# A change to a kernel

A Trainium2 kernel in Tile for eight cores. Each change is traced through the code before it is run; then its result is given, and at the end why.

## The inputs

From the reference program:

~~~python
D_MODEL = 1024
BATCH = 1
SEQ = 256
DEPTH = 2
N_A_LAYERS = DEPTH // 2
N_B_LAYERS = DEPTH - N_A_LAYERS
CONV_WIDTH = 3
FFN_HIDDEN = -(-8 * D_MODEL // (3 * 256)) * 256
N_HEADS = 16
N_KV_GROUPS = 4
HEADS_PER_GROUP = N_HEADS // N_KV_GROUPS
HEAD_DIM = 64
L_CMP = 32
D_CMP = 16
L_SLC = 64
N_SEL = 16
WINDOW = 512
CMP_HIDDEN = 256
Q_BLOCK = 64
N_KV_SETS = 6
RMS_EPS = 1e-5
NEG_INF = -1e30
FORCE_BONUS = 1e4
kernel_name = "yoco_shortconv_nsa_hybrid"
_drawn_inputs = setup_float32
def setup_float32(seed: int = 0) -> dict:
    key = jax.random.key(0)
    ks = jax.random.split(key, 24)
    def w(k, shape, fan_in):
        return jax.random.normal(k, shape, jnp.float32) * (fan_in ** -0.5)
    def gain(k, shape):
        return 1.0 + 0.02 * jax.random.normal(k, shape, jnp.float32)
    D, F = D_MODEL, FFN_HIDDEN
    kv_w = N_KV_GROUPS * HEAD_DIM
    qg_w = N_HEADS * HEAD_DIM + 3 * N_HEADS
    return {
        "x": jax.random.normal(ks[0], (BATCH, SEQ, D), jnp.float32),
        "a_norm": gain(ks[1], (N_A_LAYERS, D)),
        "a_w_in": w(ks[2], (N_A_LAYERS, D, 3 * D), D),
        "a_conv": w(ks[3], (N_A_LAYERS, CONV_WIDTH, D), CONV_WIDTH),
        "a_w_out": w(ks[4], (N_A_LAYERS, D, D), D),
        "kv_norm": gain(ks[5], (D,)),
        "w_kv": w(ks[6], (D, N_KV_SETS * kv_w), D),
        "cmp_pe_k": 0.02 * jax.random.normal(ks[7], (L_CMP, HEAD_DIM), jnp.float32),
        "cmp_w1_k": w(ks[8], (L_CMP * HEAD_DIM, CMP_HIDDEN), L_CMP * HEAD_DIM),
        "cmp_w2_k": w(ks[9], (CMP_HIDDEN, HEAD_DIM), CMP_HIDDEN),
        "cmp_pe_v": 0.02 * jax.random.normal(ks[10], (L_CMP, HEAD_DIM), jnp.float32),
        "cmp_w1_v": w(ks[11], (L_CMP * HEAD_DIM, CMP_HIDDEN), L_CMP * HEAD_DIM),
        "cmp_w2_v": w(ks[12], (CMP_HIDDEN, HEAD_DIM), CMP_HIDDEN),
        "b_norm": gain(ks[13], (N_B_LAYERS, D)),
        "b_w_qg": w(ks[14], (N_B_LAYERS, D, qg_w), D),
        "b_w_o": w(ks[15], (N_B_LAYERS, N_HEADS * HEAD_DIM, D), N_HEADS * HEAD_DIM),
        "f_norm": gain(ks[16], (DEPTH, D)),
        "f_w_gu": w(ks[17], (DEPTH, D, 2 * F), D),
        "f_w_down": w(ks[18], (DEPTH, F, D), F),
        "final_norm": gain(ks[19], (D,)),
    }
def setup_float32(seed=0):
    import zlib
    import numpy as np
    out = dict(_drawn_inputs(seed))
    spreads = {}
    factors = {'kv_norm': 8.0,
     'cmp_pe_k': 26.177,
     'cmp_pe_v': 64.0,
     'b_norm': 8.0,
     'f_norm': 3.616,
     'final_norm': 8.043}
    for name, (base, spread) in spreads.items():
        noise = np.random.default_rng([zlib.crc32(name.encode()), seed]).standard_normal(out[name].shape)
        drawn = base * np.exp(spread * noise) if base else spread * noise
        out[name] = __import__('jax').numpy.asarray(drawn.astype(out[name].dtype))
    for name, factor in factors.items():
        out[name] = (out[name] * factor).astype(out[name].dtype)
    return out
def setup_inputs():
    return {k: jnp.asarray(v).astype(jnp.bfloat16) for k, v in setup_float32(0).items()}
~~~

## The kernel

This version passes the check below.

~~~python
from contextlib import ExitStack
import numpy as np
import ml_dtypes
from concourse import mybir
import concourse.bass as bass
F32 = mybir.dt.float32
F16 = mybir.dt.float16
BF = mybir.dt.bfloat16
I32 = mybir.dt.int32
AF = mybir.ActivationFunctionType
ALU = mybir.AluOpType
AX = mybir.AxisListType
ALL8 = ("core_a", "core_b", "hbm")
T = 128
FH = 352
def input_shard_spec():
    return {
        "a_conv": (None, None, ALL8),
        "a_w_out": (None, None, ALL8),
        "kv_norm": (ALL8,),
        "w_kv": (ALL8, None),
        "cmp_pe_k": ("hbm", None),
        "cmp_pe_v": ("hbm", None),
        "cmp_w1_k": ("hbm", None),
        "cmp_w1_v": ("hbm", None),
        "b_norm": (None, ALL8),
        "b_w_qg": (None, ALL8, None),
        "b_w_o": (None, None, ALL8),
        "f_norm": (None, ALL8),
        "f_w_down": (None, ALL8, None),
    }
def _consts(nc):
    eye = np.eye(128)
    c16 = np.zeros((128, 240), np.float16)
    p = np.arange(128)
    c16[p, 48 + p % 16] = 1
    c16[p, 112 + 64 * (p // 16 % 2) + 16 * (p // 32) + p % 16] = 1
    mask = np.where(np.arange(128)[None, :] <= np.arange(128)[:, None], 0.0, -1e30)
    t = np.arange(256)
    vis = np.where((np.arange(15) * 16 + 31)[None, :] <= t[:, None], 0.0, -1e30)
    cm = vis.reshape(2, 128, 15).transpose(1, 0, 2).reshape(128, 30)
    rv = (np.arange(128) >= 31).astype(np.float64)[:, None]
    cbf = np.concatenate([mask, cm, rv], 1).astype(ml_dtypes.bfloat16)
    slopes = 2.0 ** (-8.0 * np.arange(1, 17) / 16)
    hi = slopes.astype(np.float16)
    lo = (slopes - hi.astype(np.float64)).astype(np.float16)
    qa = np.zeros((2, 8, 2, 256), np.float16)
    for c in range(8):
        for hd in range(2):
            qa[0, c, hd] = hi[2 * c + hd]
            qa[1, c, hd] = lo[2 * c + hd]
    pos = np.arange(256)
    cen = np.arange(15) * 16 + 15.5
    ka = np.concatenate([pos, pos, cen])[None].repeat(2, 0).astype(np.float16)
    return (nc.inline_tensor(eye.astype(ml_dtypes.bfloat16), name="k_eye"), nc.inline_tensor(c16, name="k_c16"),
            nc.inline_tensor(cbf, name="k_cbf"),
            nc.inline_tensor(qa.reshape(2, 8, 512), name="k_qa"), nc.inline_tensor(ka, name="k_ka"))
def kernel(tc, ins, outs):
    nc = tc.nc
    V, S, G, PE, SY = nc.vector, nc.scalar, nc.gpsimd, nc.tensor, nc.sync
    out = outs[0]
    pid = nc.sync.partition_id()
    pidv = nc.vector.partition_id()
    pidg = nc.gpsimd.partition_id()
    parv, parg, pair = pidv % 2, pidg % 2, (pidg // 2) * 2
    deye, d16, dbf, dqa, dka = _consts(nc)
    H = range(2)
    with tc.sbuf_pool(name="w", bufs=1) as wp, tc.sbuf_pool(name="wk", bufs=2) as wk, \
            tc.psum_pool(name="mm", bufs=5) as pm, tc.psum_pool(name="tp", bufs=2) as pt, \
            tc.psum_pool(name="wm", bufs=1) as pw, \
            tc.manual_schedule():
        def mm(name="mm"):
            return pm.tile([128, 512], F32, name=name, tag="mm")
        def tp(name="tp"):
            return pt.tile([128, 1024], F16, name=name, tag="tp")
        def sb(name, shape, dt=F16):
            return wp.tile(shape, dt, name=name)
        def tmp(name, shape, dt=F32):
            return wk.tile(shape, dt, name=name, tag=name)
        def bt(ap, shape):
            return ap.unsqueeze(len(ap.shape)).to_broadcast(shape)
        flight = []
        def dep(i, on):
            tc.add_manual_dep(i.ins, on.ins.name, mybir.DependencyInfo(
                mybir.DependencyClass.Sync, mybir.DependencyReason.DATA), reason="load window")
        def load(out_, in_, gated=True, after=None):
            i = SY.dma_start(out=out_, in_=in_)
            if after is not None:
                dep(i, after)
            if gated:
                if len(flight) >= 6:
                    tc.add_manual_dep(i.ins, flight[-6].ins.name, mybir.DependencyInfo(
                        mybir.DependencyClass.Sync, mybir.DependencyReason.DATA), reason="bounded queue")
                flight.append(i)
            return i
        xt = [sb(f"xt{h}", [128, 1024], BF) for h in H]
        eyeb = sb("eyeb", [128, 128], BF)
        ga8 = sb("ga8", [8, 128], BF)
        gst = sb("gst", [4, 128], BF)
        identbf = eyeb[:]
        SY.dma_start(out=xt[0][:], in_=ins["x"][0, 0:T, :])
        S.dma_start(out=eyeb[:], in_=deye[:, :])
        G.dma_start(out=ga8[:], in_=ins["a_norm"][0].rearrange("(j p) -> j p", p=128))
        S.dma_start(out=xt[1][:], in_=ins["x"][0, T:2 * T, :])
        gcv = sb("gcv", [3, 128], BF)
        dumb = sb("dumb", [128, 512], BF)
        V.memset(dumb[:], 0.0)
        ones32 = sb("ones32", [128, 128], F32)
        V.memset(ones32[:], 1.0)
        onesb = sb("onesb", [128, 1], BF)
        V.memset(onesb[:], 1.0)
        kvr = sb("kvr", [128, 2, 8, 16])
        vt = [sb(f"vt{h}", [128, 2, 65]) for h in H]
        vc = sb("vc", [15, 65])
        for t in vt:
            G.memset(t[:, :, 64:65], 1.0)
        G.memset(vc[:, 64:65], 1.0)
        idle = pw.tile([128, 512], F32, name="idle")
        epst = sb("epst", [128, 1], F32)
        V.memset(epst[:], 1e-5)
        def preload(func):
            t = tmp("tbl", [128, 1])
            S.activation(out=t[:], in_=ones32[:, 0:1], func=func)
        preload(AF.Sqrt)
        def warm(n, cols=512):
            for _ in range(n):
                PE.matmul(idle[:, 0:cols], dumb[:, 0:128], dumb[:, 0:cols], start=True, stop=True)
        wview = ins["a_w_in"][0].rearrange("(k p) (t c) -> p k t c", p=128, t=3)
        win = [sb(f"win{t}", [128, 8, 128], BF) for t in range(3)]
        def load_win(t):
            for k in (0, 4):
                load(win[t][:, k:k + 4, :], wview[:, k:k + 4, t, bass.ds(pid * 128, 128)])
        load_win(1)
        load_win(2)
        G.dma_start(out=gcv[:], in_=ins["a_conv"][0])
        G.dma_start(out=gst[0:2, :], in_=ins["f_norm"][:, :])
        G.dma_start(out=gst[2:3, :], in_=ins["kv_norm"][:].unsqueeze(0))
        G.dma_start(out=gst[3:4, :], in_=ins["b_norm"][:, :])
        load_win(0)
        pe = [sb(f"pe{i}", [8, 128], BF) for i in range(2)]
        c16 = sb("c16", [128, 240])
        id16 = sb("id16", [128, 128])
        ident16 = id16[:]
        xown = sb("xown", [128, 2, 128], BF)
        wout = sb("wout", [128, 8, 128], BF)
        load(wout[:], ins["a_w_out"][0].rearrange("(p j) c -> p j c", j=8))
        wgu = [sb(f"wgu{l}", [128, 8, 2, FH], BF) for l in range(2)]
        wdn = [sb(f"wdn{l}", [128, 3, 1024], BF) for l in range(2)]
        def load_gu(l, which=range(8), after=None):
            gv = ins["f_w_gu"][l].rearrange("(k p) (t c) -> p k t c", p=128, t=2)
            for w in which:
                t, k0 = w // 4, 2 * (w % 4)
                load(wgu[l][:, k0:k0 + 2, t, :], gv[:, k0:k0 + 2, t, bass.ds(pid * FH, FH)], after=after)
        def load_dn(l, after=None):
            for k in range(2):
                load(wdn[l][:, k, :], ins["f_w_down"][l, 128 * k:128 * k + 128, :], after=after)
            load(wdn[l][0:96, 2, :], ins["f_w_down"][l, 256:352, :])
        load_gu(0, range(3))
        wkvr = sb("wkvr", [128, 6, 4, 64], BF)
        wqgr = sb("wqgr", [128, 1072], BF)
        cbf = sb("cbf", [128, 159], BF)
        qT = sb("qT", [66, 2, 256])
        kT = sb("kT", [66, 2, 256])
        kcT = sb("kcT", [66, 15])
        w1 = [sb(f"w1{i}", [128, 8, 256], BF) for i in range(2)]
        w2 = [sb(f"w2{i}", [128, 2, 64], BF) for i in range(2)]
        wo = sb("wo", [128, 8, 128], BF)
        gfin = sb("gfin", [64, 256], BF)
        def load_mid(after):
            load(wkvr[:], ins["w_kv"].rearrange("p (t g d) -> p t g d", t=6, g=4), after=after)
            load_dn(0)
            load(wqgr[:], ins["b_w_qg"][0])
            for i, n in enumerate("kv"):
                load(pe[i][:], ins[f"cmp_pe_{n}"].rearrange("(a b) d -> a (b d)", b=2), False)
            load(qT[64:66, :, :].rearrange("p a b -> p (a b)"), dqa[:, bass.ds(pid, 1), :].rearrange("a o b -> a (o b)"), False)
            load(kT[64:66, :, :].rearrange("p a b -> p (a b)"), dka[:, 0:512], False)
            load(kcT[64:66, :], dka[:, 512:527], False)
            load(cbf[:], dbf[:, :])
        def load_w1(i, after, qs=range(4)):
            for q in qs:
                load(w1[i][:, 4 * q:4 * q + 4, :], ins[f"cmp_w1_{'kv'[i]}"][512 * q:512 * q + 512, :].rearrange("(k p) c -> p k c", p=128), after=after)
        def load_rest(after):
            load(wo[:], ins["b_w_o"][0].rearrange("(p j) c -> p j c", j=8), after=after)
            load_gu(1, range(3, 8), after)
        def load_last(after):
            load_dn(1, after)
            load(c16[:], d16[:, :])
            load(gfin[:], ins["final_norm"].rearrange("(j c) -> j c", j=4).unsqueeze(1).to_broadcast([4, 16, 256]), False)
        mask = cbf[:, 0:128]
        def rsqrt16(v, name):
            o = sb(f"{name}r", [128, 1], F32)
            a = sb(f"{name}a", [128, 1], F32)
            y = sb(f"{name}y", [128, 1], F32)
            steps = [lambda: V.tensor_scalar(out=a[:].bitcast(I32), in0=v.bitcast(I32), scalar1=1, scalar2=None, op0=ALU.arith_shift_right),
                     lambda: V.tensor_scalar(out=y[:].bitcast(I32), in0=a[:].bitcast(I32), scalar1=-1.0, scalar2=float(0x5f3759df),
                                             op0=ALU.mult, op1=ALU.add)]
            for c, d in ((-3.0, y), (-12.0, o)):
                steps.append(lambda: V.scalar_tensor_tensor(out=a[:], in0=y[:], scalar=v, in1=y[:], op0=ALU.mult, op1=ALU.mult))
                steps.append(lambda c=c, d=d: V.scalar_tensor_tensor(out=d[:], in0=a[:], scalar=c, in1=y[:], op0=ALU.add, op1=ALU.mult))
            return o, steps
        def run(*lists):
            for i in range(max(len(l) for l in lists)):
                for l in lists:
                    if i < len(l):
                        l[i]()
        bu_all = [sb(f"bu_all{h}", [128, 8, T]) for h in H]
        o_all = [sb(f"o_all{h}", [128, 8, T]) for h in H]
        hg_all = [[sb(f"hg_all{i}{h}", [128, 8, T]) for h in H] for i in range(3)]
        ss_all = [[sb(f"ss_all{i}{h}", [128, 8, 1], F32) for h in H] for i in range(3)]
        p_all = [sb(f"p_all{h}", [128, 8, T]) for h in H]
        f_cuts = (((0, 512), (512, 512)), ((0, 512), (512, 256), (768, 256)))
        f_all = [[sb(f"f_all{h}{i}", [128, n]) for i, (_, n) in enumerate(f_cuts[h])] for h in H]
        f_res = [sb(f"f_res{h}", [128, T]) for h in H]
        hp_all = [sb(f"hp_all{i}", [128, 8, 32]) for i in H]
        y_all = [[sb(f"y_all{h}{i}", [128, 2, 256]) for i in H] for h in H]
        ssf_all = [sb(f"ssf_all{h}", [128, 4, 1], F32) for h in H]
        wka = sb("wka", [128, 8, 256])
        wkq = sb("wkq", [128, 8, 128])
        wkv_ = sb("wkv_", [128, 8, 134])
        parts = iter((([*bu_all, *hg_all[0], *ss_all[0]], 5),
                      ([wka, wkq, wkv_, *p_all, *hg_all[1], *ss_all[1], *hp_all], 10),
                      ([*o_all, *hg_all[2], *ss_all[2], *f_res], 6),
                      ([*f_all[0], *f_all[1], *y_all[0], *y_all[1], *ssf_all], 11)))
        with ExitStack() as stack:
            cc, sems = None, None
            def exchange():
                nonlocal cc, sems
                stack.close()
                outs_, n = next(parts)
                cc = stack.enter_context(tc.collective(replica_groups=[list(range(8))], shared_outs=[t[:] for t in outs_], sems=n))
                sems = iter(cc.sems)
            exchange()
            joint = []
            def send(dst, src, join=None, **kw):
                s = joint[0] if join is False else next(sems)
                inc = cc.remote_dma_broadcast_einops(dst, src, remote_sem=s, **kw)
                if join:
                    joint[:] = s, inc, dst
                elif join is False:
                    cc.wait_inc(s, inc + joint[1], acquire=[joint[2], dst])
                else:
                    cc.wait_inc(s, inc, acquire=[dst])
            AG = "R p f -> S p R f"
            AGX = dict(repeat="R (q j) t -> S (R q) j t", sizes={"j": 8})
            A2A = "R p S t -> S p R t"
            warm(6)
            xT = [[sb(f"xT{h}{q}", [128, 2, T]) for q in range(4)] for h in H]
            ss0 = sb("ss0", [128, 2], F32)
            gap = mm("gap").bitcast(BF)
            PE.transpose(gap[:, 0:8], ga8[:], eyeb[0:8, 0:8])
            gA = sb("gA", [128, 8], F32)
            V.tensor_copy(out=gA[:], in_=gap[:, 0:8])
            xps = {}
            for h, ks, ps in ((0, range(4), tp("xpa")), (0, range(4, 8), tp("xpb")), (1, range(4), mm("xpc")), (1, range(4, 8), mm("xpd"))):
                ps = ps[:].bitcast(BF)
                for k in ks:
                    o = ps[:, (k - ks[0]) * 128:(k - ks[0] + 1) * 128]
                    PE.transpose(o, xt[h][:, k * 128:(k + 1) * 128], identbf)
                    xps[h, k] = (ps, k - ks[0])
            for h in H:
                scr = tmp("scr", [128, 1024], BF)
                S.activation(out=scr[:], in_=xt[h][:], func=AF.Square, accum_out=ss0[:, h:h + 1])
            sd0 = sb("sd0", [128, 2], F32)
            S.activation(out=sd0[:], in_=ss0[:], func=AF.Sqrt, scale=1.0 / 1024, bias=epst[:, 0:1])
            def scale_x(h, q):
                ps, k = xps[h, 2 * q]
                V.tensor_mul(out=xT[h][q][:], in0=ps[:, k * 128:k * 128 + 256].rearrange("p (k t) -> p k t", k=2),
                             in1=bt(gA[:, 2 * q:2 * q + 2], [128, 2, T]))
            for q in range(4):
                scale_x(0, q)
            gcp = tp("gcp").bitcast(BF)
            PE.transpose(gcp[:, 0:3], gcv[:], eyeb[0:3, 0:3])
            gC = sb("gC", [128, 3], F32)
            V.tensor_copy(out=gC[:], in_=gcp[:, 0:3])
            r16 = sb("r16", [128, 2])
            with nc.allow_low_precision(reason="one rounding to the activations' format"):
                V.reciprocal(out=r16[:], in_=sd0[:])
            for q in range(2):
                scale_x(1, q)
            for k in range(4, 8):
                ps, o = xps[1, k]
                S.activation(out=xT[1][k // 2][:, k % 2, :], in_=ps[:, o * 128:(o + 1) * 128], func=AF.Copy, scale=gA[:, k:k + 1])
            for h in H:
                V.tensor_copy(out=xown[:, h, :], in_=xt[h][:, bass.ds(pidv * 128, 128)])
            warm(2)
            G.tensor_copy(out=ident16, in_=identbf)
            cv = sb("cv", [128, 2 + 256])
            G.memset(cv[:, 0:2], 0.0)
            pcv = [None, [mm("pcv1")] * 2, None]
            pcv[0] = [mm("pcv0") for _ in H]
            def inproj(t, hs=H, ks=range(8)):
                for h in hs:
                    o = pcv[t][h][:, 0:T] if t != 1 else pcv[t][h][:, h * T:(h + 1) * T]
                    for k in ks:
                        PE.matmul(o, win[t][:, k, :], xT[h][k // 2][:, k % 2, :], start=k == 0, stop=k == 7)
            cvd = sb("cvd", [128, 3, 128], BF)
            for j in range(3):
                G.tensor_scalar(out=cvd[:, j, :], in0=identbf, scalar1=gC[:, j:j + 1], scalar2=None, op0=ALU.mult)
            inproj(1, (0,))
            prr0 = tp("prr0").bitcast(F32)
            for h in H:
                PE.matmul(prr0[:, h * T:(h + 1) * T], r16[:, h:h + 1].to_broadcast([128, 128]), ident16, start=True, stop=True)
            inproj(1, (1,))
            rq0 = sb("rq0", [128, 256], F32)
            S.activation(out=rq0[:], in_=prr0[:, 0:256], func=AF.Square)
            rb0 = sb("rb0", [128, 256], F32)
            S.copy(out=rb0[:], in_=prr0[:, 0:256])
            cvr = sb("cvr", [128, 256], F32)
            pcv[2] = [mm("pcv2") for _ in H]
            inproj(2)
            inproj(0, H, range(4))
            pu_ = [tp("pconv").bitcast(F32), mm("pconv")]
            for h in H:
                t = slice(h * T, (h + 1) * T)
                V.tensor_mul(out=cvr[:, t], in0=pcv[1][0][:, t], in1=rq0[:, t])
            for h in H:
                t = slice(h * T, (h + 1) * T)
                V.tensor_mul(out=cv[:, 2 + h * T:2 + (h + 1) * T], in0=pcv[2][h][:, 0:T], in1=cvr[:, t])
            for h in H:
                for j in range(3):
                    PE.matmul(pu_[h][:, 0:T], cvd[:, j, :], cv[:, j + h * T:j + (h + 1) * T], start=j == 0, stop=j == 2)
                inproj(0, (h,), range(4, 8))
            gps = tp("gps").bitcast(BF)
            PE.transpose(gps[:, 0:4], gst[:], eyeb[0:4, 0:4])
            gT = sb("gT", [128, 4], F32)
            FG = [gT[:, 0:1], gT[:, 1:2]]
            GK, GB = gT[:, 2:3], gT[:, 3:4]
            bb = sb("bb", [128, 256], F32)
            bu_ = []
            for h in H:
                t = slice(h * T, (h + 1) * T)
                bu = sb(f"bu{h}", [128, T])
                V.tensor_mul(out=bb[:, t], in0=pu_[h][:, 0:T], in1=rb0[:, t])
                bu_.append(V.tensor_mul(out=bu[:], in0=pcv[0][h][:, 0:T], in1=bb[:, t]))
                send(bu_all[h][:], bu[:], **AGX)
            load_gu(0, (3, 4), bu_[1])
            V.tensor_copy(out=gT[:], in_=gps[:, 0:4])
            warm(3)
            hgs = [[sb(f"hg{i}{h}", [128, T]) for h in H] for i in range(3)]
            hr = [[sb(f"hr{i}{h}", [128, T]) for h in H] for i in range(3)]
            hr[1] = hgs[1]
            ssb = [[sb(f"ssb{i}{h}", [128, 1], F32) for h in H] for i in range(3)]
            sq_ = []
            def square(src):
                sq = tmp("sq", [128, T], BF)
                sq_.append(S.activation(out=sq[:], in_=src, func=AF.Square))
                return sq
            def part_ss(i, h, sq):
                pss = mm("pss")
                PE.matmul(pss[:, 0:1], sq[:], onesb[:], start=True, stop=True)
                return lambda: V.tensor_scalar_add(out=ssb[i][h][:], in0=pss[:, 0:1], scalar1=128 * 1e-5)
            def send_ss(i, h):
                send(ss_all[i][h][:], ssb[i][h][:], join=None if i == 1 else h == 0, repeat=AG)
            def rstd16(i, h):
                ss = sb(f"ss{i}{h}", [128, 1], F32)
                r_, steps = rsqrt16(ss[:, 0:1], f"rs{i}{h}")
                return r_, [lambda: V.reduce_sum(out=ss[:], in_=ss_all[i][h][:].rearrange("p r o -> p o r"), axis=AX.X)] + steps
            def out_proj(i, wt, all_, res, gain, nw):
                sq = []
                for h in H:
                    ps = mm("pwo")
                    PE.matmul(ps[:, 0:T], *res(h), start=True, stop=False)
                    for j in range(8):
                        PE.matmul(ps[:, 0:T], wt[:, j, :], all_[h][:, j, :], start=False, stop=j == 7)
                    e_ = S.activation(out=hgs[i][h][:], in_=ps[:, 0:T], func=AF.Copy, scale=gain)
                    send(hg_all[i][h][:], hgs[i][h][:], repeat=AG)
                    sq.append(square(ps[:, 0:T]))
                    V.tensor_copy(out=hr[i][h][:], in_=ps[:, 0:T])
                warm(2)
                ad = [part_ss(i, h, sq[h]) for h in H]
                warm(nw - 2)
                for h in H:
                    e_ = ad[h]()
                for h in H:
                    send_ss(i, h)
                if i == 0:
                    load_gu(0, (5, 6, 7), sq_[-1])
                    load_mid(e_)
                else:
                    load_last(sq_[-1])
            def send_res():
                for h in H:
                    ps = tp("hT")
                    PE.transpose(ps[:, 0:T], hr[2][h][:], ident16)
                    hT = sb(f"hT{h}", [128, T])
                    S.copy(out=hT[:], in_=ps[:, 0:T])
                    send(f_res[h][:], hT[:], join=h == 0, rearrange="R (S q) c -> S (R q) c", sizes={"q": 16})
                exchange()
            out_proj(0, wout, bu_all, lambda h: (xown[:, h, :], identbf), FG[0], 4)
            preload(AF.Tanh)
            exchange()
            early = sb("early", [128, 2], F32)
            G.tensor_copy(out=early[:, 0:1], in_=ones32[:, bass.ds(parg, 1)])
            G.tensor_copy(out=early[:, 1:2], in_=ones32[:, bass.ds(pair, 1)])
            KS = ((0, 128), (1, 128), (2, 96))
            def ffn(l, i, down, mid=None, then=None, early=None):
                pg, pu, act, actT = [], [], [None] * 2, [None] * 2
                for h in H:
                    pg.append(mm("pg"))
                    pu.append(mm("pu"))
                def gu(h, t, ks):
                    for k in ks:
                        m_ = PE.matmul((pg, pu)[t][h][:, 0:FH], hg_all[i][h][:, k, :], wgu[l][:, k, t, :], start=k == 0, stop=k == 7)
                th, a = [None] * 2, [None] * 2
                def tanh(h):
                    th[h] = tmp("th", [128, FH])
                    S.activation(out=th[h][:], in_=pg[h][:, 0:FH], func=AF.Tanh, scale=r[h][:, 0:1])
                def mul1(h):
                    a[h] = tmp("a", [128, FH])
                    V.scalar_tensor_tensor(out=a[h][:], in0=th[h][:], scalar=1.0, in1=pg[h][:, 0:FH], op0=ALU.add, op1=ALU.mult)
                def mul2(h):
                    act[h] = tmp("act", [128, FH], F16)
                    V.scalar_tensor_tensor(out=act[h][:], in0=pu[h][:, 0:FH], scalar=rr[h][:, 0:1], in1=a[h][:], op0=ALU.mult, op1=ALU.mult)
                def turn(h):
                    ps = tp("aps")
                    actT[h] = tmp("actT", [128, 3, T], F16)
                    for k, n in KS:
                        PE.transpose(ps[0:n, k * 128:(k + 1) * 128], act[h][:, 128 * k:128 * k + n], ident16)
                    E = S.copy if h == 0 else V.tensor_copy
                    E(out=actT[h][:, 0:2, :].rearrange("p a b -> p (a b)"), in_=ps[:, 0:256])
                    E(out=actT[h][0:96, 2, :], in_=ps[0:96, 256:384])
                gu(0, 0, range(8))
                if early:
                    early()
                rA, rB = rstd16(i, 0), rstd16(i, 1)
                run(rA[1], rB[1])
                r = [rA[0], rB[0]]
                rr = [tmp(f"rr{h}", [128, 1]) for h in H]
                for h in H:
                    V.scalar_tensor_tensor(out=rr[h][:], in0=r[h][:], scalar=2.0, in1=r[h][:], op0=ALU.mult, op1=ALU.mult)
                gu(1, 0, range(8))
                tanh(0)
                tanh(1)
                preload(AF.Sqrt)
                mul1(0)
                gu(0, 1, range(8))
                mul1(1)
                mul2(0)
                if mid:
                    mid(0)
                gu(1, 1, range(5))
                turn(0)
                if mid:
                    mid(1)
                gu(1, 1, range(5, 8))
                mul2(1)
                down(0, actT, lambda: turn(1))
                down(1, actT)
                if then:
                    then()
            def evac2(dst, ps, h, hf):
                return (V.tensor_copy if h == 1 and hf == 1 else S.copy)(out=dst, in_=ps)
            def down0(h, actT, between=None):
                part = tmp("part", [128, 8, T], F16)
                for hf in range(2):
                    split = h == 1 and hf == 1
                    pds = [mm("pd"), mm("pd")] if split else [mm("pd")]
                    for m in range(4):
                        pd, c = (pds[m // 2], m % 2) if split else (pds[0], m)
                        for k, n in KS:
                            PE.matmul(pd[:, c * T:(c + 1) * T], wdn[0][0:n, k, (4 * hf + m) * 128:(4 * hf + m + 1) * 128],
                                      actT[h][0:n, k, :], start=k == 0, stop=k == 2)
                    if split:
                        S.copy(out=part[:, 4:6, :].rearrange("p a b -> p (a b)"), in_=pds[0][:, 0:256])
                        V.tensor_copy(out=part[:, 6:8, :].rearrange("p a b -> p (a b)"), in_=pds[1][:, 0:256])
                    else:
                        e_ = evac2(part[:, 4 * hf:4 * hf + 4, :].rearrange("p a b -> p (a b)"), pds[0][:], h, hf)
                    if hf == 0 and between:
                        scale_q()
                        between()
                send(p_all[h][:], part[:], rearrange=A2A)
                if h == 0:
                    load_w1(0, e_, (0,))
            wsa = sb("wsa", [128, 8, 256])
            wsq = sb("wsq", [128, 8, 128])
            wsv = sb("wsv", [128, 8, 134])
            def scale_a(i):
                va = wsa.rearrange("p (g e) (t d) -> p e g t d", e=2, t=4)
                for e in H if i == 0 else ():
                    S.activation(out=va[:, e, :, 3], in_=wkvr[:, 4], func=AF.Copy, scale=GK)
                    V.tensor_scalar_mul(out=va[:, e, :, 0:3].rearrange("p g t d -> p t g d"), in0=wkvr[:, 0:3], scalar1=GK)
                if i == 0:
                    send(wka[:], wsa[:], join=True, rearrange=A2A)
                for e in H if i else ():
                    vb = wsv[:, e::2, 0:128].rearrange("p g (t d) -> p t g d", t=2)
                    S.activation(out=vb, in_=wkvr[:, 3:6:2], func=AF.Copy, scale=GK)
            def scale_q():
                G.tensor_scalar_mul(out=wsv[:, :, 128:134], in0=wqgr[:, 1024:1072].rearrange("p (s c) -> p s c", s=8), scalar1=GB)
                V.tensor_scalar_mul(out=wsq[:], in0=wqgr[:, 0:1024].rearrange("p (s c) -> p s c", s=8), scalar1=GB)
                send(wkq[:], wsq[:], join=False, rearrange=A2A)
            def put_pe():
                for i in range(2):
                    ps = tp("peps").bitcast(BF)
                    PE.transpose(ps[:, 0:8], pe[i][:], eyeb[0:8, 0:8])
                    V.tensor_copy(out=kvr[:, i, :, 15], in_=ps[:, 0:8])
            ffn(0, 0, down0, mid=scale_a, then=put_pe)
            warm(1)
            add_ss = [None] * 2
            def total(h):
                ps = mm("psum")
                PE.matmul(ps[:, 0:T], ident16, hr[0][h][:], start=True, stop=False)
                for r in range(8):
                    PE.matmul(ps[:, 0:T], ident16, p_all[h][:, r, :], start=False, stop=r == 7)
                e_ = V.tensor_copy(out=hgs[1][h][:], in_=ps[:, 0:T])
                if h == 0:
                    load_w1(0, e_, (1,))
                send(hg_all[1][h][:], hgs[1][h][:], repeat=AG)
                return square(ps[:, 0:T])
            sqa = total(0)
            warm(2)
            sqb = total(1)
            load_w1(1, sq_[-1], (0, 1))
            add_ss[0] = part_ss(1, 0, sqa)
            add_ss[0]()
            send_ss(1, 0)
            pkv, pk_, pq_, pvv = mm("pkv"), mm("pk_"), mm("pq_"), [mm("pvv"), None]
            prr = tp("prr").bitcast(F32)
            def half(h):
                return slice(h * T, (h + 1) * T)
            def proj(j, h):
                x = hg_all[1][h]
                for k in range(8):
                    if j < 3:
                        w = (wka[:, k, 0:128], wka[:, k, 128:256], wkq[:, k, :])[j]
                        o = (pkv[:, half(h)], pk_[:, half(h)], pq_[:, half(h)])[j]
                        m_ = PE.matmul(o, w, x[:, k, :], start=k == 0, stop=k == 7)
                    else:
                        m_ = PE.matmul(pvv[h][:, 0:134], x[:, k, :], wkv_[:, k, :], start=k == 0, stop=k == 7)
                return m_
            rb1 = sb("rb1", [128, 256], F32)
            rv, rvh, rv16 = sb("rv", [128, 2], F32), sb("rvh", [128, 2], F32), sb("rv16", [128, 2])
            def rstd_rows():
                for h in H:
                    PE.matmul(prr[:, h * T:(h + 1) * T], rv16[:, h:h + 1].to_broadcast([128, 128]), ident16, start=True, stop=True)
                S.copy(out=rb1[:], in_=prr[:, 0:256])
            def cells(ap, e):
                return ap.rearrange("p (n l e) -> p e l n", l=8, e=2)[:, e]
            vraw = sb("vraw", [128, 8, 16])
            def evac_kr():
                for e in range(2):
                    V.tensor_mul(out=kvr[64 * e:64 * e + 64, 0, :, 0:15], in0=cells(pkv[0:64, bass.ds(16 * parv, 240)], e),
                                 in1=cells(rb1[0:64, bass.ds(16 * parv, 240)], e))
            def evac_vr():
                for e in range(2):
                    e_ = S.copy(out=vraw[64 * e:64 * e + 64, :, :], in_=cells(pkv[64:128, 0:256], e))
                for i, n in enumerate("kv"):
                    load(w2[i][:], ins[f"cmp_w2_{n}"].rearrange("(k p) c -> p k c", p=128), False, after=e_)
            def scale_vr():
                for e in range(2):
                    p = slice(64 * e, 64 * e + 64)
                    G.tensor_mul(out=kvr[p, 1, :, 0:15], in0=vraw[p, :, bass.ds(parg, 15)], in1=cells(rb1[p, bass.ds(16 * parg, 240)], e))
            def evac_k():
                for b in range(2):
                    V.tensor_mul(out=kT[0:64, b, :], in0=pk_[64 * b:64 * b + 64, 0:256], in1=rb1[64 * b:64 * b + 64, :])
            def evac_q():
                for hd in range(2):
                    V.scalar_tensor_tensor(out=qT[0:64, hd, :], in0=pq_[64 * hd:64 * hd + 64, 0:256], scalar=0.125,
                                           in1=rb1[64 * hd:64 * hd + 64, :], op0=ALU.mult, op1=ALU.mult)
            gate = sb("gate", [128, 2, 6], F32)
            def evac_v(h):
                o_, i_ = vt[h][:, :, 0:64], pvv[h][:, 0:128].rearrange("p (a b) -> p a b", a=2)
                if h == 0:
                    V.tensor_scalar_mul(out=o_, in0=i_, scalar1=rv[:, h:h + 1])
                else:
                    S.activation(out=o_, in_=i_, func=AF.Copy, scale=rv[:, h:h + 1])
            def gates():
                for h in H:
                    S.activation(out=gate[:, h, :], in_=pvv[h][:, 128:134], func=AF.Tanh, scale=rvh[:, h:h + 1])
                G.tensor_scalar(out=gate[:], in0=gate[:], scalar1=0.5, scalar2=0.5, op0=ALU.mult, op1=ALU.add)
            def bc(ap, n):
                return ap.unsqueeze(1).to_broadcast([ap.shape[0], n, ap.shape[1]])
            nm, P, PT, ET, po, so, pso = ([None] * 2 for _ in range(7))
            sc = [[], []]
            def masks(hd):
                sc[0].append(mm("s"))
                PE.matmul(sc[0][hd][:, 0:256].rearrange("p (u k) -> p u k", u=2), identbf, bc(mask, 2), start=True, stop=False)
            def scores(h, hd):
                if h == 0:
                    PE.matmul(sc[0][hd][:, 0:256], qT[:, hd, 0:T], kT[:, :, 0:T], start=False, stop=True)
                else:
                    s = mm("s")
                    PE.matmul(s[:], qT[:, hd, T:2 * T], kT[:, :, :], start=True, stop=False)
                    PE.matmul(s[:].rearrange("p (b k) -> p b k", b=2)[:, :, T:2 * T], identbf, bc(mask, 2), start=False, stop=True)
                    sc[1].append(s)
            def maxima(h, hd):
                if hd == 0:
                    nm[h] = sb(f"nm{h}", [128, 4], F32)
                    P[h] = sb(f"P{h}", [128, 4, 128 * (h + 1)])
                    ET[h] = sb(f"ET{h}", [128, 4, h + 1, T])
                V.tensor_reduce(out=nm[h][:, 2 * hd:2 * hd + 2], in_=sc[h][hd][:, 0:256 * (h + 1)].rearrange("p (u k) -> p u k", u=2), axis=AX.X, op=ALU.max, negate=True)
            def exps0(us):
                for u in us:
                    S.activation(out=P[0][:, u, :], in_=sc[0][u // 2][:, (u % 2) * T:(u % 2 + 1) * T], func=AF.Exp, bias=nm[0][:, u:u + 1])
            def exps1(u):
                S.activation(out=P[1][:, u, :], in_=sc[1][u // 2][:, (u % 2) * 256:(u % 2) * 256 + 256], func=AF.Exp, bias=nm[1][:, u:u + 1])
            def turnP(h, hd=0):
                ps = mm("PT").bitcast(F16)
                for i in range(4):
                    u, kt = (i, 0) if h == 0 else (2 * hd + i // 2, i % 2)
                    PE.transpose(ps[:, i * T:(i + 1) * T], P[h][:, u, kt * T:(kt + 1) * T], ident16)
                return ps
            def evacP(h, ps, hd=0):
                (S.copy if hd else V.tensor_copy)(out=ET[h][:, 2 * hd:2 * hd + (4 >> h), :, :].rearrange("p u k t -> p (u k t)"), in_=ps[:, 0:512])
            gv = gate[:].rearrange("p h (a b) -> p h a b", a=2)
            def pv_main(h):
                po[h] = mm("po")
                for hd in range(2):
                    for b in range(2):
                        o = 65 * (2 * hd + b)
                        for kt in range(h + 1):
                            PE.matmul(po[h][:, o:o + 65], ET[h][:, 2 * hd + b, kt, :], vt[kt][:, b, :], start=kt == 0, stop=kt == h)
            def weigh(h):
                w = tmp(f"w{h}", [128, 2, 2])
                pov = po[h][:, 0:260].rearrange("p (a b c) -> p a b c", a=2, b=2)
                gated = [lambda: G.tensor_mul(out=w[:], in0=w[:], in1=gv[:, h, :, 1:3])] if h == 0 else []
                return [lambda: V.reciprocal(out=w[:], in_=pov[:, :, :, 64])] + gated + [
                        lambda: V.tensor_mul(out=so[h][:, 1:3].rearrange("p b a d -> p a b d"), in0=pov[:, :, :, 0:64], in1=bt(w[:], [128, 2, 2, 64]))]
            def weigh_cmp():
                pov = poc[:, 0:256].rearrange("p (h a c) -> p h a c", h=2, a=2)
                return [lambda h=h: V.tensor_mul(out=so[h][:, 0], in0=pov[:, h], in1=bt(wc[:, h], [128, 2, 64])) for h in H]
            def collect(h, bs):
                for i, b in enumerate(bs):
                    if h == 1 and b > 0:
                        for hd in H:
                            PE.matmul(pso[h][64 * hd:64 * hd + 64, 0:T], so[h][:, b, hd, :], dgate[:, hd, b - 1, :], start=False, stop=i == 2)
                    else:
                        PE.matmul(pso[h][:, 0:T], so[h][:, b, :, :].rearrange("p a d -> p (a d)"), ident16, start=i == 0, stop=i == 2)
            hp = [sb(f"hp{i}", [128, 32]) for i in range(2)]
            hs = [sb(f"hs{i}", [128, 32], F32) for i in range(2)]
            hb = [sb(f"hb{i}", [128, 2, 15], F32) for i in range(2)]
            th = [sb(f"tht{i}", [128, 2, 15], F32) for i in range(2)]
            hidT = [sb(f"hidT{i}", [128, 2, 15]) for i in range(2)]
            def hidden(i):
                ph = tp("ph").bitcast(F32)
                for c in range(2):
                    for l in range(8):
                        PE.matmul(ph[:, 16 * c:16 * c + 16], w1[i][:, l, c * 128:(c + 1) * 128], kvr[:, i, l, :], start=l == 0, stop=l == 7)
                o_ = (S.copy, V.tensor_copy)[i](out=hp[i][:], in_=ph[:, 0:32])
                send(hp_all[i][:], hp[i][:], repeat=AG)
                return o_
            def add_bias(i):
                G.tensor_add(out=hs[i][:].unsqueeze(1), in0=hp_all[i][:, bass.ds(pair, 1), :], in1=hp_all[i][:, bass.ds(pair + 1, 1), :])
                h_ = hs[i][:].rearrange("p (c n) -> p c n", c=2)
                G.tensor_add(out=hb[i][:], in0=h_[:, :, 0:15], in1=bt(h_[:, :, 15], [128, 2, 15]))
            def tanh_h(i):
                S.activation(out=th[i][:], in_=hb[i][:], func=AF.Tanh, scale=0.5)
            def silu2(i):
                V.scalar_tensor_tensor(out=hidT[i][:], in0=th[i][:], scalar=1.0, in1=hb[i][:], op0=ALU.add, op1=ALU.mult)
            warm(1)
            m_ = proj(1, 0)
            add_ss[1] = part_ss(1, 1, sqb)
            add_ss[1]()
            send_ss(1, 1)
            proj(0, 0)
            proj(2, 0)
            ssv, sdv = sb("ssv", [128, 2], F32), sb("sdv", [128, 2], F32)
            for h in H:
                V.reduce_sum(out=ssv[:, h:h + 1], in_=ss_all[1][h][:].rearrange("p r o -> p o r"), axis=AX.X)
            S.activation(out=sdv[:], in_=ssv[:], func=AF.Sqrt, scale=1.0 / 1024)
            with nc.allow_low_precision(reason="one rounding to the activations' format"):
                V.reciprocal(out=rv16[:], in_=sdv[:])
            V.reciprocal(out=rv[:], in_=sdv[:])
            G.tensor_scalar_mul(out=rvh[:], in0=rv[:], scalar1=0.5)
            send(wkv_[:], wsv[:], rearrange=A2A)
            proj(0, 1)
            evac_vr()
            rstd_rows()
            evac_kr()
            scale_vr()
            proj(1, 1)
            proj(2, 1)
            masks(0)
            evac_k()
            load_gu(1, range(3), hidden(0))
            preload(AF.Exp)
            masks(1)
            evac_q()
            load_rest(hidden(1))
            add_bias(0)
            add_bias(1)
            exchange()
            scores(0, 0)
            scores(0, 1)
            scores(1, 0)
            maxima(0, 0)
            maxima(0, 1)
            exps0((0,))
            tanh_h(0)
            exps0((1, 2, 3))
            scores(1, 1)
            proj(3, 0)
            maxima(1, 0)
            silu2(0)
            maxima(1, 1)
            pk = tp("pk").bitcast(F32)
            for c in range(2):
                PE.matmul(pk[0:64, 0:15], w2[0][:, c, :], hidT[0][:, c, :], start=c == 0, stop=c == 1)
            S.activation(out=kcT[0:64, :], in_=pk[0:64, 0:15], func=AF.Copy, scale=0.5)
            tanh_h(1)
            silu2(1)
            pt0 = turnP(0)
            psc = pk[:, 64:124]
            for h in H:
                for hd in range(2):
                    PE.matmul(psc[:, 15 * (2 * h + hd):15 * (2 * h + hd) + 15], qT[:, hd, half(h)], kcT[:], start=h == 0 and hd == 0, stop=False)
                PE.matmul(psc[:, 30 * h:30 * h + 30].rearrange("p (a b) -> p a b", a=2), identbf, bc(cbf[:, 128 + 15 * h:143 + 15 * h], 2), start=False, stop=h == 1)
            pvv[1] = tp("pvv1").bitcast(F32)
            proj(3, 1)
            exps1(0)
            exps1(1)
            nmc = sb("nmc", [128, 4], F32)
            cs = sb("cs", [128, 60], F32)
            evacP(0, pt0)
            V.tensor_reduce(out=nmc[:], in_=psc.rearrange("p (u k) -> p u k", u=4), axis=AX.X, op=ALU.max, negate=True)
            V.tensor_add(out=cs[:].rearrange("p (u k) -> p u k", u=4), in0=psc.rearrange("p (u k) -> p u k", u=4), in1=bt(nmc[:], [128, 4, 15]))
            evac_v(0)
            pvc = pvv[1][:, 192:256]
            for c in range(2):
                PE.matmul(pvc[0:15, :], hidT[1][:, c, :], w2[1][:, c, :], start=c == 0, stop=c == 1)
            Pc = sb("Pc", [128, 60])
            exps1(2)
            S.activation(out=Pc[:], in_=cs[:], func=AF.Exp)
            gates()
            rc, wc = sb("rc", [128, 2, 2], F32), sb("wc", [128, 2, 2], F32)
            dgate = sb("dgate", [128, 2, 2, 128])
            exps1(3)
            S.activation(out=vc[:, 0:64], in_=pvc[0:15, :], func=AF.Copy, scale=0.5)
            pt1 = turnP(1, 0)
            V.reduce_sum(out=rc[:].rearrange("p a b -> p (a b)"), in_=Pc[:].rearrange("p (u k) -> p u k", u=4), axis=AX.X)
            evacP(1, pt1, 0)
            V.reciprocal(out=rc[:], in_=rc[:])
            evac_v(1)
            for h in H:
                so[h] = sb(f"so{h}", [128, 3, 2, 64])
            pv_main(0)
            ptc = mm("ptc").bitcast(F16)
            for u in range(4):
                PE.transpose(ptc[0:15, u * T:(u + 1) * T], Pc[:, 15 * u:15 * u + 15], ident16)
            a = weigh(0)
            a[0]()
            a[1]()
            G.tensor_mul(out=gate[:, 0, 0:6:3], in0=gate[:, 0, 0:6:3], in1=cbf[:, 158:159].to_broadcast([128, 2]))
            G.tensor_mul(out=wc[:], in0=rc[:], in1=gv[:, :, :, 0])
            G.tensor_mul(out=dgate[:], in0=ident16.unsqueeze(1).unsqueeze(1).to_broadcast([128, 2, 2, 128]), in1=bt(gv[:, 1, :, 1:3], [128, 2, 2, 128]))
            ETc = sb("ETc", [15, 512])
            V.tensor_copy(out=ETc[:], in_=ptc[0:15, 0:512])
            pt2 = turnP(1, 1)
            a[2]()
            evacP(1, pt2, 1)
            poc = mm("poc")
            for h in H:
                for hd in range(2):
                    o = 64 * (2 * h + hd)
                    PE.matmul(poc[:, o:o + 64], ETc[:, (2 * h + hd) * T:(2 * h + hd + 1) * T], vc[:, 0:64], start=True, stop=True)
            pv_main(1)
            b, c = weigh(1), weigh_cmp()
            run((c[0], c[1], b[0], b[1]))
            for h in H:
                pso[h] = tp("pso").bitcast(F32)
                collect(h, ((1, 2, 0), (0, 1, 2))[h])
                warm(3 - 2 * h)
                ob = sb(f"ob{h}", [128, T])
                S.copy(out=ob[:], in_=pso[h][:, 0:T])
                send(o_all[h][:], ob[:], **AGX)
            warm(1)
            out_proj(2, wo, o_all, lambda h: (ident16, hgs[1][h][:]), FG[1], 2)
            def down1(h, actT, between=None):
                for i, (o, w) in enumerate(f_cuts[h]):
                    part = sb(f"partf{h}{i}", [128, w])
                    pd = mm("pdf")
                    for k, n in KS:
                        PE.matmul(pd[:, 0:w], actT[h][0:n, k, :], wdn[1][0:n, k, o:o + w], start=k == 0, stop=k == 2)
                    (V.tensor_copy if h == 1 and i == 1 else S.copy)(out=part[:], in_=pd[:, 0:w])
                    if i == 0 and between:
                        between()
                    send(f_all[h][i][:], part[:], rearrange="R (S q) c -> S (R q) c", sizes={"q": 16})
            ffn(1, 2, down1, early=send_res)
            pfs, yg, ssf = [], [], []
            def final_sum(h, js):
                for e in H if js[0] == 0 else ():
                    PE.matmul(pfs[h][0:64, e * T:(e + 1) * T], c16[:, 112 + 64 * e:176 + 64 * e], f_res[h][:], start=e == 0, stop=False)
                for j in js:
                    for (o, n), f in zip(f_cuts[h], f_all[h]):
                        if o <= 256 * j < o + n:
                            PE.matmul(pfs[h][0:64, 0:256], c16[:, 48 - 16 * j:112 - 16 * j], f[:, 256 * j - o:256 * j - o + 256], start=False, stop=j == 3)
            def final_sq(h):
                sqf = tmp("sqf", [64, 256])
                ssf.append(tmp("ssf", [64, 1]))
                S.activation(out=sqf[:], in_=pfs[h][0:64, 0:256], func=AF.Square, accum_out=ssf[h][:, 0:1])
                yg.append(tmp("yg", [64, 256], F16))
                V.tensor_mul(out=yg[h][:], in0=pfs[h][0:64, 0:256], in1=gfin[:])
                send(ssf_all[h][:], ssf[h][:], repeat="R (j q) c -> S (R q) j c", sizes={"j": 4})
            def final_send(h, i):
                send(y_all[h][i][:], yg[h][32 * i:32 * i + 32, :], repeat="R (j q) c -> S (R q) j c", sizes={"j": 2})
            rf = [sb(f"rf{h}", [128, 1], F32) for h in H]
            yo = [[sb(f"yo{h}{i}", [128, 2, 256], BF) for i in H] for h in H]
            def rf_sum(h):
                V.reduce_sum(out=rf[h][:], in_=ssf_all[h][:].rearrange("p j o -> p o j"), axis=AX.X)
            def rf_sqrt(h):
                S.activation(out=rf[h][:], in_=rf[h][:], func=AF.Sqrt, scale=1.0 / 1024, bias=epst[:, 0:1])
            def rf_inv(h):
                V.reciprocal(out=rf[h][:], in_=rf[h][:])
            def final_store(h, i, eng):
                V.tensor_scalar_mul(out=yo[h][i][:], in0=y_all[h][i][:], scalar1=rf[h][:, 0:1])
                eng.dma_start(out=out[0, h * T:(h + 1) * T, 512 * i:512 * i + 512], in_=yo[h][i][:].rearrange("p j c -> p (j c)"))
            for h in H:
                pfs.append(mm("pf"))
            final_sum(0, range(4))
            final_sq(0)
            final_send(0, 0)
            final_sum(1, range(4))
            rf_sum(0)
            final_sq(1)
            final_send(0, 1)
            final_send(1, 0)
            final_send(1, 1)
            rf_sqrt(0)
            rf_inv(0)
            rf_sum(1)
            rf_sqrt(1)
            final_store(0, 0, SY)
            rf_inv(1)
            final_store(0, 1, SY)
            final_store(1, 0, S)
            final_store(1, 1, SY)
~~~

## The check

Each version is built for the chip and then run in the instruction-level simulator with its race detector on. The run must end, and the outputs must be finite and agree with the reference within bounds. A version can fail by a data race, a semaphore race, a deadlock, NaN or inf, wrong values, a read of memory that it has not written, or a refusal by the build. The simulator fills memory that was never written with NaN and refuses most reads of bytes that still belong to an earlier tile. Tile gives a tile its slot at its first write; tiles of one tag take their slots in the order in which the code first writes them, while other ready work may be reordered; a deadlock over slots is found when the kernel is built. The race detector takes semaphore waits and drains, with what follows from them, as order. Queue order serves between TensorE's matmuls and transposes, except in the row-tile case below; on another engine it does not order a compute instruction's write after an earlier compute instruction's read, whatever the distance. It also counts as data races, when nothing orders them, two engines on one PSUM bank and 32-partition quadrant, reads included; two matmuls from different row tiles of one tiling mode into one bank and quadrant; and two Pool instructions in which different Q7 cores both read or both write the same 16 partitions, the cores being counted from each operand's start partition. A wait on an engine's compute instruction covers its earlier compute instructions. Most reads of SBUF or PSUM bytes last written under another tensor's name are refused, padding included.

## Change 1, to the kernel above

~~~diff
--- before.py
+++ after.py
@@ -111,10 +111,13 @@
         V.memset(onesb[:], 1.0)
         kvr = sb("kvr", [128, 2, 8, 16])
         vt = [sb(f"vt{h}", [128, 2, 65]) for h in H]
-        vc = sb("vc", [15, 65])
+        vc = sb("vc", [128, 64])
+        Pc = sb("Pc", [128, 4, 32])
+        hid1 = sb("hid1", [128, 2, 4, 32])
         for t in vt:
             G.memset(t[:, :, 64:65], 1.0)
-        G.memset(vc[:, 64:65], 1.0)
+        G.memset(Pc[:], 0.0)
+        G.memset(hid1[:], 0.0)
         idle = pw.tile([128, 512], F32, name="idle")
         epst = sb("epst", [128, 1], F32)
         V.memset(epst[:], 1e-5)
@@ -629,7 +632,7 @@
             hs = [sb(f"hs{i}", [128, 32], F32) for i in range(2)]
             hb = [sb(f"hb{i}", [128, 2, 15], F32) for i in range(2)]
             th = [sb(f"tht{i}", [128, 2, 15], F32) for i in range(2)]
-            hidT = [sb(f"hidT{i}", [128, 2, 15]) for i in range(2)]
+            hidT = [sb("hid0", [128, 2, 15])[:], hid1[:, :, :, 0:15]]
             def hidden(i):
                 ph = tp("ph").bitcast(F32)
                 for c in range(2):
@@ -645,7 +648,8 @@
             def tanh_h(i):
                 S.activation(out=th[i][:], in_=hb[i][:], func=AF.Tanh, scale=0.5)
             def silu2(i):
-                V.scalar_tensor_tensor(out=hidT[i][:], in0=th[i][:], scalar=1.0, in1=hb[i][:], op0=ALU.add, op1=ALU.mult)
+                for o, t, b in [(hidT[i][:, c], bc(th[i][:, c], 4), bc(hb[i][:, c], 4)) for c in H] if i else [(hidT[i], th[i][:], hb[i][:])]:
+                    V.scalar_tensor_tensor(out=o, in0=t, scalar=1.0, in1=b, op0=ALU.add, op1=ALU.mult)
             warm(1)
             m_ = proj(1, 0)
             add_ss[1] = part_ss(1, 1, sqb)
@@ -716,17 +720,16 @@
             evac_v(0)
             pvc = pvv[1][:, 192:256]
             for c in range(2):
-                PE.matmul(pvc[0:15, :], hidT[1][:, c, :], w2[1][:, c, :], start=c == 0, stop=c == 1)
-            Pc = sb("Pc", [128, 60])
+                PE.matmul(pvc, hid1[:, c].rearrange("p u k -> p (u k)"), w2[1][:, c, :], start=c == 0, stop=c == 1)
             exps1(2)
-            S.activation(out=Pc[:], in_=cs[:], func=AF.Exp)
+            S.activation(out=Pc[:, :, 0:15], in_=cs[:].rearrange("p (u k) -> p u k", u=4), func=AF.Exp)
             gates()
             rc, wc = sb("rc", [128, 2, 2], F32), sb("wc", [128, 2, 2], F32)
             dgate = sb("dgate", [128, 2, 2, 128])
             exps1(3)
-            S.activation(out=vc[:, 0:64], in_=pvc[0:15, :], func=AF.Copy, scale=0.5)
+            S.activation(out=vc[:], in_=pvc, func=AF.Copy, scale=0.5)
             pt1 = turnP(1, 0)
-            V.reduce_sum(out=rc[:].rearrange("p a b -> p (a b)"), in_=Pc[:].rearrange("p (u k) -> p u k", u=4), axis=AX.X)
+            V.reduce_sum(out=rc[:].rearrange("p a b -> p (a b)"), in_=Pc[:, :, 0:15], axis=AX.X)
             evacP(1, pt1, 0)
             V.reciprocal(out=rc[:], in_=rc[:])
             evac_v(1)
@@ -734,16 +737,15 @@
                 so[h] = sb(f"so{h}", [128, 3, 2, 64])
             pv_main(0)
             ptc = mm("ptc").bitcast(F16)
-            for u in range(4):
-                PE.transpose(ptc[0:15, u * T:(u + 1) * T], Pc[:, 15 * u:15 * u + 15], ident16)
+            PE.transpose(ptc[:, 0:T], Pc[:].rearrange("p u k -> p (u k)"), ident16)
             a = weigh(0)
             a[0]()
             a[1]()
             G.tensor_mul(out=gate[:, 0, 0:6:3], in0=gate[:, 0, 0:6:3], in1=cbf[:, 158:159].to_broadcast([128, 2]))
             G.tensor_mul(out=wc[:], in0=rc[:], in1=gv[:, :, :, 0])
             G.tensor_mul(out=dgate[:], in0=ident16.unsqueeze(1).unsqueeze(1).to_broadcast([128, 2, 2, 128]), in1=bt(gv[:, 1, :, 1:3], [128, 2, 2, 128]))
-            ETc = sb("ETc", [15, 512])
-            V.tensor_copy(out=ETc[:], in_=ptc[0:15, 0:512])
+            ETc = sb("ETc", [128, T])
+            V.tensor_copy(out=ETc[:], in_=ptc[:, 0:T])
             pt2 = turnP(1, 1)
             a[2]()
             evacP(1, pt2, 1)
@@ -751,7 +753,8 @@
             for h in H:
                 for hd in range(2):
                     o = 64 * (2 * h + hd)
-                    PE.matmul(poc[:, o:o + 64], ETc[:, (2 * h + hd) * T:(2 * h + hd + 1) * T], vc[:, 0:64], start=True, stop=True)
+                    rows = slice(32 * (2 * h + hd), 32 * (2 * h + hd) + 15)
+                    PE.matmul(poc[:, o:o + 64], ETc[rows, :], vc[rows, :], start=True, stop=True)
             pv_main(1)
             b, c = weigh(1), weigh_cmp()
             run((c[0], c[1], b[0], b[1]))
~~~

### Trace

1. Hunks in order.
   - Top allocations: `vc` goes from [15, 65] to [128, 64]. `Pc` [128, 4, 32] and `hid1` [128, 2, 4, 32] are created early and zeroed on Pool. The ones column of `vc` is gone.
   - `hidT` becomes a list of two access patterns, with `hidT[1]` a view of `hid1[:, :, :, 0:15]`.
   - `silu2(1)` becomes two VectorE instructions, one per `c`.
   - The `pvc` matmul now yields 128 rows, the Exp writes `Pc[:, :, 0:15]`, and the `vc` evacuation and `rc` sum change shape.
   - Four transposes into `ptc` (tag `mm`) become one, and `ETc` becomes [128, 128].
   - The four `poc` matmuls (tag `mm`, one bank) take rows 0:15, 32:47, 64:79 and 96:111.

2. Space in the `w` pool, per partition, before padding. `vc` 130 → 128, `Pc` 120 → 256, `hid1` 60 → 512, `ETc` 1024 → 256. The sum falls by about 180 bytes, so growth is no question.

3. Lost ones column: does anything still read `vc[:, 64:65]`? The old reader was `vc[:, 0:64]` only, and the compressed denominators come from `rc` through `Pc`. Nothing reads column 64, so removing that memset costs nothing.

4. Shapes in `silu2`. For i = 1 and c = 0, `o = hidT[1][:, 0]` is [128, 4, 15]. `bc(th[1][:, 0], 4)` unsqueezes [128, 15] and broadcasts it to [128, 4, 15], and the same holds for `hb`. Both SBUF inputs start at partition 0, so no different-quadrant hazard arises. For i = 0, `hidT[0]` is already an access pattern of [128, 2, 15], which `hidT[0][:, c, :]` in the `pk` matmul can index. `bc` is defined before `silu2`. The write to `hid1` follows the Pool memset of the same tile; Tile tracks that overlap and places the semaphore.

5. Unwritten bytes: are the padding columns 15..31 of each group of `hid1` defined? `G.memset(hid1[:], 0.0)` covers all 256 elements per partition and nothing else writes columns 15..31. The same holds for `G.memset(Pc[:], 0.0)`, whose padding survives the Exp into `Pc[:, :, 0:15]`. The full reads in the matmul and the transpose meet zeros there.

6. The `pvc` matmul. The stationary operand `hid1[:, c]` flattened is [128, 128], and the moving operand `w2[1][:, c, :]` is [128, 64]. The output `pvv[1][:, 192:256]` is [128, 64] in fp32, ending at byte 1024 of the bank. Its `start=True` clears the written bits over all four quadrants of that bank instead of one. Could that spoil a group? `proj(3, 1)` into columns 0:134 has issued its k = 7 matmul already, and matmuls complete in order. Only bits are cleared, the data stays for `gates` and `evac_v(1)`, and no further accumulation touches 0:134.

7. Values. Row 32u + n of `pvc` holds the hidden vector n times `w2` for each u, so `vc` rows 32u..32u+14 hold four copies of the 15 compressed values. The Exp input is [128, 4, 15] and matches its output. `rc` sums 15 terms per u, as before. The transpose puts column 32u + n of `Pc` at row 32u + n of `ptc`: 128 f16 elements, unit step, even count, so every pair is an aligned word. `ETc[32u:32u+15, :]` is therefore the transposed weights of unit u. The arithmetic intended for `poc` is right.

8. The `poc` loop by hand.
   - h = 0, hd = 0: rows 0:15, output columns 0:64.
   - h = 0, hd = 1: rows 32:47, columns 64:128.
   - h = 1, hd = 0: rows 64:79, columns 128:192.
   - h = 1, hd = 1: rows 96:111, columns 192:256.

   Both operands of each start on the same partition, one of 0/32/64/96, which the tile position rule allows. K = 15 fits a 32-row strip. M = 128, so every matmul writes partitions 0 to 127, that is, all four quadrants.

9. Do these four share a bank? `poc = mm("poc")` is a [128, 512] fp32 tile, exactly 2 KiB per partition, so columns 0:64 and 64:128 lie in one bank. Before the change all four used rows 0:15, one row tile, and TensorE queue order served. Now the row tiles are 0, 32, 64 and 96 of the same 32-row mode.

10. Does anything order them? The Trainium skill's PSUM page says that different row tiles may not access one bank at the same time, that software must ensure this, and that such writes from one tiling mode into one bank × quadrant collide on the chip. Disjoint columns do not help, since collisions go by bank and quadrant; at 64 fp32 columns each, the raised-error case applies. The loop has nothing between iterations: no instruction on another engine reads `poc` until `weigh_cmp`, and no manual dependency is added. Tile gives two TensorE instructions only queue order, which is not enough across row tiles. So the h = 0, hd = 0 and h = 0, hd = 1 matmuls form an unordered pair of writes to one bank in all four quadrants.

11. Do the `start=True` flags change this? Each output is a single matmul with nothing to accumulate, so clearing the bits harms no values. The fault is the concurrency alone, and it holds on every core, whatever the schedule.

12. Remaining places. `pv_main(1)` follows with K = 128 into another `mm` tile. The `mm` tag order is unchanged: `ptc`, then `PT`, then `poc`, then `po`. The later Pool instructions on `gate`, `wc` and `dgate` are untouched, and the new memsets start at partition 0 over 128 partitions, so each Q7 core keeps its own 16 partitions.

13. Weighing. Shapes, zero padding, written bits and space all close. One certain fault remains: four row-tiled matmuls at rows 0, 32, 64 and 96 into the single bank of `poc` with only queue order between them. A build refusal of the row slices is not suggested by the position rule. The race detector should report a data race on `poc` at the second of these matmuls.

Verdict before the run: it fails with a data race (chance of passing: 4 in 100).

### Result

The version failed with a data race.

~~~text
concourse.bass_interp.WorkerRaceCondition: Worker process crashed during simulation: 2 (exit code 1), 3 (exit code 1), 4 (exit code 1), 5 (exit code 1), 6 (exit code 1), 7 (exit code 1), 8 (exit code 1)
Worker 2 raised bass_rust.PsumBankConflict: PSUM bank conflict (core 1): PE WRITE(poc_963) and the earlier PE WRITE(poc_963) both use PSUM bank 0, partitions 0-31, and nothing orders them: the earlier instruction is PE instruction #712 and engine PE is only synchronized with PE instructions through #702. PSUM collision: two Tensor Engine matmuls from different row tiles (stationary operands at SBUF partitions 0 and 32, tiling mode 32x128) write the same PSUM bank quadrant (partitions 0-127 and 0-127) without ordering. The PE array runs different row tiles of one tiling mode concurrently; on tr [cut]
Prior Instruction I-964 :  PE Matmult wait:S[Activation_88]>=51 out=[dt.float32@poc_963_set:[[512, 128], [1, 64]]] in=[dt.float16@vc_136_set:[[64, 15], [1, 64]], dt.float16@ETc_954_set:[[128, 15], [1, 128]]] start_tensor_calc=True stop_tensor_calc=True tile_size=(32, 128) tile_position=(0, 0) ldweights=False  layer=timed_kernel
Current Instruction I-965 :  PE Matmult out=[dt.float32@poc_963_set+64:[[512, 128], [1, 64]]] in=[dt.float16@vc_136_set+2048:[[64, 15], [1, 64]], dt.float16@ETc_954_set+4096:[[128, 15], [1, 128]]] start_tensor_calc=True stop_tensor_calc=True tile_size=(32, 128) tile_position=(32, 0) ldweights=False  layer=timed_kernel
Prior Instruction Traceback:
File "kernel.py", line 757, in kernel
PE.matmul(poc[:, o:o + 64], ETc[rows, :], vc[rows, :], start=True, stop=True)
Current Instruction Traceback:
File "kernel.py", line 757, in tile
~~~

## Trying a fix

Steps 9 and 10 found it: I-964 at tile_position (0, 0) and I-965 at (32, 0) both write poc_963, PSUM bank 0, with PE synchronized only through #702 against #712. A repair must separate all four row tiles; four mm tiles do so and keep the row slices.

~~~diff
--- before.py
+++ after.py
@@ -620,6 +620,6 @@
                         lambda: V.tensor_mul(out=so[h][:, 1:3].rearrange("p b a d -> p a b d"), in0=pov[:, :, :, 0:64], in1=bt(w[:], [128, 2, 2, 64]))]
             def weigh_cmp():
-                pov = poc[:, 0:256].rearrange("p (h a c) -> p h a c", h=2, a=2)
-                return [lambda h=h: V.tensor_mul(out=so[h][:, 0], in0=pov[:, h], in1=bt(wc[:, h], [128, 2, 64])) for h in H]
+                return [lambda h=h, hd=hd: V.tensor_scalar_mul(out=so[h][:, 0, hd, :], in0=poc[2 * h + hd][:, 0:64], scalar1=wc[:, h, hd:hd + 1])
+                        for h in H for hd in H]
             def collect(h, bs):
                 for i, b in enumerate(bs):
@@ -750,13 +750,12 @@
             a[2]()
             evacP(1, pt2, 1)
-            poc = mm("poc")
+            poc = [mm("poc") for _ in range(4)]
             for h in H:
                 for hd in range(2):
-                    o = 64 * (2 * h + hd)
                     rows = slice(32 * (2 * h + hd), 32 * (2 * h + hd) + 15)
-                    PE.matmul(poc[:, o:o + 64], ETc[rows, :], vc[rows, :], start=True, stop=True)
+                    PE.matmul(poc[2 * h + hd][:, 0:64], ETc[rows, :], vc[rows, :], start=True, stop=True)
             pv_main(1)
             b, c = weigh(1), weigh_cmp()
-            run((c[0], c[1], b[0], b[1]))
+            run((*c, *b))
             for h in H:
                 pso[h] = tp("pso").bitcast(F32)
~~~

Each row tile now owns a bank, so no two of them write one bank and quadrant. Tag mm has five slots: the four poc tiles and po for h = 1 fill them. The five earlier tiles, ending with po for h = 0, ptc and the last PT, have all their readers issued before the poc matmuls, so no slot cycle appears. Four per-partition scalar multiplies preserve the values. A fault hidden behind the collision remains the main risk. Chance of passing: 87 in 100.

The patched version passed the check.

The run confirms that the patch cures the fault: the row tiles stay and no longer share a bank. It was not run on a chip. "A repair must separate all four row tiles" is too strong, since one row tile for all four matmuls, as before the change, or waits between them would also do. It gives up one shared bank and the two-instruction compressed weighing, now four; the next `pwo` needs a slot that `poc` or `po` frees. No hunk was tested alone.

## Why change 1 failed

The rule that decides the case is that queue order does not serve between matmuls of different row tiles of one tiling mode that write one PSUM bank and quadrant, disjoint columns or not. It stands in the check's message and in the Trainium skill's PSUM page, which agree. Before the change all four matmuls read partitions 0:15, one row tile, where queue order sufficed.

A chip would be harmed: that page reports a collision error for such writes at 4 or more fp32 columns per matmul, and each here has 64.

The trace in hindsight. Steps 8 to 10 decided it and hold: four start partitions, all quadrants written, one bank, and only queue order between the matmuls. The byte counts of step 2 recount to 1334 before and 1152 after, a fall of 182.

The failing run settles that the build accepts the row slices and the space, since the simulator reached the `poc` loop. It did not reach a comparison of values. The patched version leaves the lines of steps 5 to 7 as they were and passes, which bears out their zero padding, written bits and values.

To carry over. When matmul operands are moved to different 32-partition row groups of one tiling mode, check whether their outputs share a PSUM bank and quadrant with no wait or drain between the matmuls; disjoint columns and TensorE queue order do not protect them.
